# A change to a kernel

A Trainium2 kernel in Tile. Each change is traced through the code before it is run; then its result is given, and at the end why.

## The inputs

From the reference program:

~~~python
D_MODEL = 1024
BATCH = 1
SEQ = 1024
DEPTH = 1
MEM_LEN = 256
N_HEADS_MLA = 8
QK_NOPE_DIM = 64
QK_ROPE_DIM = 32
QK_HEAD_DIM = QK_NOPE_DIM + QK_ROPE_DIM
V_HEAD_DIM = 64
Q_LORA_RANK = 3 * D_MODEL // 8
KV_LORA_RANK = D_MODEL // 4
MLA_WIDTH = N_HEADS_MLA * V_HEAD_DIM
CONV_WIDTH = D_MODEL // 2
CONV_K = 3
N_HEADS_MEM = 4
MEM_HEAD_DIM = 128
MEM_WIDTH = N_HEADS_MEM * MEM_HEAD_DIM
N_BRANCH = 3
ROPE_BASE = 10000.0
Q_BLOCK = 128
EPS = 1e-6
IN_SIZES = (Q_LORA_RANK, KV_LORA_RANK, QK_ROPE_DIM,
            CONV_WIDTH, CONV_WIDTH, CONV_WIDTH,
            MEM_WIDTH,
            MLA_WIDTH, CONV_WIDTH, MEM_WIDTH,
            N_BRANCH * D_MODEL)
IN_WIDTH = sum(IN_SIZES)
kernel_name = 'hybrid_mla_shortconv_memxattn_encoder'
_drawn_inputs = setup_inputs
def setup_inputs(seed: int = 0) -> dict:
    key = jax.random.key(seed)
    ks = jax.random.split(key, 24)
    def nrm(k, shape, scale):
        return jax.random.normal(k, shape, jnp.float32) * scale
    def gain(k, shape):
        return 1.0 + 0.1 * jax.random.normal(k, shape, jnp.float32)
    x = nrm(ks[0], (BATCH, SEQ, D_MODEL), 1.0)
    mem = nrm(ks[1], (BATCH, MEM_LEN, D_MODEL), 1.0)
    offset = jax.random.randint(ks[2], (BATCH, 1), 0, 1024, dtype=jnp.int32)
    positions = jnp.arange(SEQ, dtype=jnp.int32)[None, :] + offset
    return {
        'x': x,
        'mem': mem,
        'positions': positions,
        'norm_g': gain(ks[3], (DEPTH, D_MODEL)),
        'w_in': nrm(ks[4], (DEPTH, D_MODEL, IN_WIDTH), D_MODEL ** -0.5),
        'b_gate': nrm(ks[5], (DEPTH, N_BRANCH * D_MODEL), 0.1),
        'q_norm_g': gain(ks[6], (DEPTH, Q_LORA_RANK)),
        'w_uq': nrm(ks[7], (DEPTH, Q_LORA_RANK, N_HEADS_MLA * QK_HEAD_DIM), Q_LORA_RANK ** -0.5),
        'kv_norm_g': gain(ks[8], (DEPTH, KV_LORA_RANK)),
        'w_ukv': nrm(ks[9], (DEPTH, KV_LORA_RANK, N_HEADS_MLA * (QK_NOPE_DIM + V_HEAD_DIM)), KV_LORA_RANK ** -0.5),
        'q_head_g': gain(ks[10], (DEPTH, QK_HEAD_DIM)),
        'k_head_g': gain(ks[11], (DEPTH, QK_HEAD_DIM)),
        'conv_w': nrm(ks[12], (DEPTH, CONV_K, CONV_WIDTH), CONV_K ** -0.5),
        'conv_b': nrm(ks[13], (DEPTH, CONV_WIDTH), 0.1),
        'mem_norm_g': gain(ks[14], (DEPTH, D_MODEL)),
        'w_mkv': nrm(ks[15], (DEPTH, D_MODEL, 2 * MEM_WIDTH), D_MODEL ** -0.5),
        'mem_q_g': gain(ks[16], (DEPTH, MEM_HEAD_DIM)),
        'mem_k_g': gain(ks[17], (DEPTH, MEM_HEAD_DIM)),
        'w_br_attn': nrm(ks[18], (DEPTH, MLA_WIDTH, D_MODEL), MLA_WIDTH ** -0.5),
        'w_br_conv': nrm(ks[19], (DEPTH, CONV_WIDTH, D_MODEL), CONV_WIDTH ** -0.5),
        'w_br_mem': nrm(ks[20], (DEPTH, MEM_WIDTH, D_MODEL), MEM_WIDTH ** -0.5),
        'w_out': nrm(ks[21], (DEPTH, D_MODEL, D_MODEL), D_MODEL ** -0.5),
    }
def setup_inputs(seed=0):
    import zlib
    import numpy as np
    out = dict(_drawn_inputs(seed))
    spreads = {}
    factors = {'b_gate': 4.716,
     'q_norm_g': 8.0,
     'kv_norm_g': 8.0,
     'q_head_g': 8.0,
     'k_head_g': 8.0,
     'mem_norm_g': 8.0,
     'mem_q_g': 8.0,
     'mem_k_g': 8.0,
     'conv_b': 6.672}
    for name, (base, spread) in spreads.items():
        noise = np.random.default_rng([zlib.crc32(name.encode()), seed]).standard_normal(out[name].shape)
        drawn = base * np.exp(spread * noise) if base else spread * noise
        out[name] = __import__('jax').numpy.asarray(drawn.astype(out[name].dtype))
    for name, factor in factors.items():
        out[name] = (out[name] * factor).astype(out[name].dtype)
    return out
~~~

## The kernel

This version passes the check below. Parts that the changes do not touch are left out, as marked.

~~~python
from contextlib import ExitStack
import numpy as np
import concourse.bass as bass
import concourse.tile as tile
from concourse import mybir
from concourse.masks import make_identity
F32 = mybir.dt.float32
F32R = mybir.dt.float32r
I32 = mybir.dt.int32
AF = mybir.ActivationFunctionType
ALU = mybir.AluOpType
AX = mybir.AxisListType
PSUM = bass.MemoryType.PSUM
P = 128
S = 1024
D = 1024
TB = S // P
KT = D // P
M = 256
H = 8
DN, DR, DH, DV = 64, 32, 96, 64
QL, KL = 384, 256
HM, DM = 4, 128
EPS = 1e-6
MAGIC = 12582912.0
NB = 256
# ... lines 27 to 38 left out
class K:
# ... lines 40 to 43 left out
    def split(self, raw, hi, lo, eng="P", eng_lo=None):
        nc = self.nc
        eng_lo = eng_lo or eng
        if eng == "P":
            nc.gpsimd.tensor_scalar(out=hi, in0=raw, scalar1=1.0, scalar2=1.0, op0=ALU.mult, op1=ALU.mult)
        elif eng == "A":
            nc.scalar.copy(hi, raw)
        else:
            nc.vector.tensor_copy(hi, raw)
        e = nc.gpsimd if eng_lo == "P" else nc.vector
        e.tensor_tensor(out=lo, in0=raw, in1=hi.bitcast(F32), op=ALU.subtract)
    def evac(self, ps, hi, lo, scale=None):
        nc = self.nc
        if scale is None:
            nc.scalar.copy(hi, ps)
            nc.vector.tensor_tensor(out=lo, in0=ps, in1=hi.bitcast(F32), op=ALU.subtract)
        else:
            nc.scalar.activation(out=hi, in_=ps, func=AF.Copy, scale=scale)
            nc.vector.scalar_tensor_tensor(out=lo, in0=ps, scalar=scale, in1=hi.bitcast(F32), op0=ALU.mult, op1=ALU.subtract)
# ... lines 63 to 67 left out
    def mm3(self, out, lh, ll, rh, rl, f, e):
        mm = self.nc.tensor.matmul
        mm(out, lh, rh, start=f, stop=False)
        mm(out, lh, rl, start=False, stop=False)
        mm(out, ll, rh, start=False, stop=e)
    def pool(self, st, name, bufs=1, side="left", **k):
        return st.enter_context(self.tc.tile_pool(name=name, bufs=bufs, side=side, reuse_waits="tile", **k))
    def psum(self, st, name):
        return st.enter_context(self.tc.tile_pool(name=name, bufs=1, space=PSUM, reuse_waits="tile"))
    def run(self):
        tc, nc, a = self.tc, self.nc, self.a
        with ExitStack() as st:
            const = self.pool(st, "const")
            dram = st.enter_context(tc.tile_pool(name="dram", bufs=1, space=bass.MemoryType.DRAM))
            self.const = const
            self.ident = const.tile([P, P], F32, name="ident")
# ... lines 84 to 93 stand in the diff
                d[n] = dram.tile([P, 4, S], F32, name="d_" + n)
            for n in ("oc", "om", "oa"):
                for x in "hl":
                    d[n + x] = dram.tile([P, 4, S], F32, name="d_%s%s" % (n, x))
# ... lines 98 to 128 stand in the diff
        v.tensor_scalar_mul(t, ang, 4097.0)
        v.tensor_tensor(out=hi, in0=t, in1=ang, op=ALU.subtract)
        v.tensor_tensor(out=hi, in0=t, in1=hi, op=ALU.subtract)
        v.tensor_tensor(out=lo, in0=ang, in1=hi, op=ALU.subtract)
        flat = lambda x: x.rearrange("p a t c -> p (a t c)")
        h_, n_, f_ = flat(hl), flat(n2), flat(f2)
        for i, part in enumerate(reversed(_turn_parts())):
            v.tensor_scalar(out=n_, in0=h_, scalar1=part, scalar2=MAGIC, op0=ALU.mult, op1=ALU.add)
# ... lines 137 to 154 left out
        for i in range(2):
# ... lines 156 to 159 left out
            v.tensor_tensor(out=self.tabs[:, i, 1, :, 0, :], in0=t, in1=g2, op=ALU.mult)
            v.tensor_tensor(out=self.tabs[:, i, 1, :, 1, :], in0=sn, in1=g1, op=ALU.mult)
    def phase1(self, sr):
        tc, nc, a, d = self.tc, self.nc, self.a, self.d
        v, gp = nc.vector, nc.gpsimd
        with ExitStack() as st:
            wp = self.pool(st, "wu")
            wk = self.pool(st, "wk0")
# ... lines 168 to 174 stand in the diff
            wl = wlp.tile([P, KT, 672], F32R, name="wl")
            wkh = wp.tile([P, 2, 1024], F32R, name="wkh")
            wkl = wp.tile([P, 2, 1024], F32R, name="wkl")
            wqh = wp.tile([P, 3, 768], F32R, name="wuqh")
            wql = wp.tile([P, 3, 768], F32R, name="wuql")
            ones = wp.tile([1, P], F32, name="ones")
            gp.memset(ones, 1.0)
            X, HN, LT, KN, QN = {}, {}, {}, {}, {}
            def load_x(tb):
# ... lines 184 to 190 stand in the diff
                nc.scalar.copy(dst, t[:, :n])
            def stA(tb):
                ts = slice(tb * P, (tb + 1) * P)
                x = X.pop(tb)
                st1 = wk.tile([P, 2], F32, name="st1", bufs=3)
                xs = wk.tile([P, D], F32, name="xs")
                nc.scalar.activation(out=xs, in_=x, func=AF.Square, accum_out=st1[:, 0:1])
                self.rstd(st1[:, 1:2], st1[:, 0:1], D)
                if tb == 0:
                    v.tensor_scalar_mul(xs, x, st1[:, 1:2])
                else:
                    v.scalar_tensor_tensor(out=xs, in0=x, scalar=st1[:, 1:2], in1=gb, op0=ALU.mult, op1=ALU.mult)
                for g in range(2):
                    tr = ps.tile([P, 4, P], F32, name="tr", bufs=3)
                    for j in range(4):
                        kt = 4 * g + j
                        nc.tensor.transpose(tr[:, j, :], xs[:, kt * P:(kt + 1) * P], self.ident)
# ... lines 208 to 214 stand in the diff
                ts = slice(tb * P, (tb + 1) * P)
                pq = ps.tile([P, QL], F32, name="pq")
                pk = ps.tile([P, KL + DR], F32, name="pk")
                for kt in range(KT):
                    h_, l_ = self.hh[:, kt, ts], self.hl[:, kt, ts]
                    f, e = kt == 0, kt == KT - 1
# ... lines 221 to 231 stand in the diff
                self.rstd(s[:, 2:4], s[:, 0:2], 1.0)
                v.scalar_tensor_tensor(out=ls[:, :QL], in0=pq, scalar=s[:, 2:3], in1=gl[:, :QL], op0=ALU.mult, op1=ALU.mult)
                v.scalar_tensor_tensor(out=ls[:, QL:], in0=pk[:, :KL], scalar=s[:, 3:4], in1=gl[:, QL:], op0=ALU.mult, op1=ALU.mult)
                HN[tb] = (ls, kro, s[:, 4:5])
            def stC(tb):
                ls = HN[tb][0]
                hi = wk.tile([P, 5, P], F32R, name="lath")
                lo = wk.tile([P, 5, P], F32R, name="latl")
                for c0, n in ((0, 3), (3, 2)):
                    tr = ps.tile([P, 4, P], F32, name="tr", bufs=3)
                    for j in range(n):
                        nc.tensor.transpose(tr[:, j, :], ls[:, (c0 + j) * P:(c0 + j + 1) * P], self.ident)
                    self.evac(tr[:, :n, :], hi[:, c0:c0 + n, :], lo[:, c0:c0 + n, :])
                LT[tb] = (hi, lo)
# ... lines 246 to 254 left out
                pv = ps.tile([P, 4, 2, DV], F32, name="mm", bufs=3)
# ... lines 256 to 260 left out
                pk = ps.tile([P, H, DN], F32, name="mm", bufs=3)
                for k in range(2):
                    self.mm3(pk, hi[:, 3 + k, :], lo[:, 3 + k, :], wkh[:, k, :512], wkl[:, k, :512], k == 0, k == 1)
                kn = KN[tb] = wk.tile([P, H, DH], F32, name="kn")
# ... lines 265 to 273 left out
                qn = QN[tb] = wk.tile([P, H, DH], F32, name="qn")
# ... lines 275 to 277 left out
                    pq = ps.tile([P, 4, DH], F32, name="mm", bufs=3)
# ... lines 279 to 281 left out
                    sq = wk.tile([P, 4, DH], F32, name="qsq")
# ... lines 283 to 288 left out
                rb = wk.tile([P, H, DR], F32, name="rb")
# ... lines 290 to 295 left out
            def stE(tb):
                ts = slice(tb * P, (tb + 1) * P)
                for src, dst, i in ((KN.pop(tb), d["k"], 1), (QN.pop(tb), d["q"], 0)):
                    for g in range(2):
                        tr = ps.tile([P, 4, P], F32, name="tr", bufs=3)
                        for j in range(4):
                            nc.tensor.transpose(tr[:DH, j, :], src[:, 4 * g + j, :], self.ident)
                        t = wk.tile([DH, 4, 2, P], F32R, name="qkt", bufs=2)
                        self.evac(tr[:DH], t[:, :, 0, :], t[:, :, 1, :], self.hg[:, i:i + 1])
                        for x in range(2):
                            nc.sync.dma_start(dst[4 * g:4 * g + 4, :, x, ts].rearrange("h d s -> d h s"), t[:, :, x, :].bitcast(F32))
            def load_w(src, hi, lo, n, e1="P", e2="P", q=None):
                raw = wk.tile([P, D], F32, name="raw", bufs=4)
# ... lines 309 to 364 stand in the diff
    def dense(self, items):
        nc = self.nc
        wp = self.wp
# ... lines 368 to 381 stand in the diff
        split(0)
# ... lines 383 to 393 stand in the diff
            for hf in range(2):
                c = slice(hf * 512, hf * 512 + 512)
                o = self.ps.tile([P, 512], F32, name="mm", bufs=3)
                for k in range(KT):
                    w1, w2 = wh[:, k * P:(k + 1) * P], wl[:, k * P:(k + 1) * P]
                    mm(o, w1, self.hh[:, k, c], start=k == 0, stop=False)
                    yield
                    mm(o, w1, self.hl[:, k, c], start=False, stop=False)
                    yield
                    mm(o, w2, self.hh[:, k, c], start=False, stop=k == KT - 1)
                    if k == KT - 1:
                        fin(hf, c, o)
                    yield
        return body
    def pull(self, n=10 ** 9):
        for _ in range(n):
            try:
                next(self.gen)
            except StopIteration:
                return
            self.pulled += 1
    def pull_to(self, n):
        self.pull(n - self.pulled)
    def conv_items(self, wk):
        nc, a, d, v = self.nc, self.a, self.d, self.nc.vector
        items = []
        for c in range(4):
# ... lines 421 to 438 left out
            def f_g(hf, cs, o, T=T, c=c):
                t = T["t"]
                if hf == 0:
                    T["sg"] = wk.tile([P, S], F32, name="csg", bufs=1)
                sg = T["sg"]
                nc.scalar.activation(out=sg[:, cs], in_=o, func=AF.Sigmoid)
                v.tensor_tensor(out=sg[:, cs], in0=o, in1=sg[:, cs], op=ALU.mult)
                v.tensor_tensor(out=t[:, cs], in0=t[:, cs], in1=sg[:, cs], op=ALU.mult)
                if hf == 1:
                    oh = wk.tile([P, S], F32R, name="coh", bufs=1)
                    ol = wk.tile([P, S], F32R, name="col", bufs=1)
                    self.split(t, oh, ol, "A", "V")
# ... lines 451 to 457 stand in the diff
        items = []
        for c in range(4):
# ... lines 460 to 472 stand in the diff
        items = []
        for f in range(8):
            for b in range(3):
# ... lines 476 to 486 stand in the diff
        v = nc.vector
        with ExitStack() as sm:
            mp = self.pool(sm, "mp", side="right")
            mt = M // P
            self.mk = [mp.tile([P, HM, M], F32R, name="mk" + x) for x in "hl"]
            self.mv = [mp.tile([P, mt, HM * DM], F32R, name="mv" + x) for x in "hl"]
            with ExitStack() as s2:
                self.ps = self.psum(s2, "ps1")
                with ExitStack() as s3:
                    wk = self.pool(s3, "wk1", side="right")
                    conv = self.conv_items(wk)
                    mkv = self.mkv_items(wk)
# ... lines 499 to 504 stand in the diff
                    self.pull_to(192)
                    self.mem_norm(wk)
                    self.pull_to(816)
                    self.mem_kv_a(wk)
                    self.pull_to(864)
                    self.mem_kv_b(wk)
                    self.pull_to(950)
                    wq = self.pool(sm, "wqm")
                    wq_t = [wq.tile([P, KT, 512], F32R, name="wq" + x) for x in "hl"]
# ... lines 514 to 527 stand in the diff
        nc.sync.dma_start(gb, a["mem_norm_g"].partition_broadcast(P))
        for t_ in range(M // P):
            ts = slice(t_ * P, (t_ + 1) * P)
            x = wk.tile([P, D], F32, name="mx")
            nc.sync.dma_start(x, a["mem"][ts, :])
            xs = wk.tile([P, D], F32, name="mxs")
            s1 = wk.tile([P, 2], F32, name="ms1", bufs=2)
# ... lines 535 to 538 left out
            for g in range(2):
                tr = self.ps.tile([P, 4, P], F32, name="tr1", bufs=1)
# ... lines 541 to 545 left out
    def mkv_items(self, wk):
# ... lines 547 to 550 left out
        items = []
        for kt in range(KT):
            def body(wh, wl, kt=kt):
                f, e = kt == 0, kt == KT - 1
                for t_ in range(M // P):
                    ts = slice(t_ * P, (t_ + 1) * P)
                    for lhs, w, s_, e_ in ((self.mh, wh, f, False), (self.mh, wl, False, False), (self.ml, wh, False, e)):
# ... lines 558 to 564 stand in the diff
        for t_ in range(M // P):
            self.evac(self.pm[t_][:, 1, :], self.mv[0][:, t_, :], self.mv[1][:, t_, :])
            kn = wk.tile([P, HM, DM], F32, name="mkn", bufs=2)
            self.head_norm(wk, kn, self.pm[t_][:, 0, :].rearrange("p (h d) -> p h d", d=DM), HM, DM)
            self.mkn.append(kn)
    def mem_kv_b(self, wk):
        nc = self.nc
        for t_ in range(M // P):
            ts = slice(t_ * P, (t_ + 1) * P)
            tr = self.ps.tile([P, 4, P], F32, name="tr1", bufs=1)
# ... lines 575 to 586 left out
    def mem_attn(self, st, wq):
        tc, nc, a, d = self.tc, self.nc, self.a, self.d
        v, ps = nc.vector, self.ps
        mt = M // P
        sc = DM ** -0.5
        wk = self.pool(st, "wk3", bufs=2, side="right")
        QN, QT, PR, PT = {}, {}, {}, {}
        def q(tb):
            ts = slice(tb * P, (tb + 1) * P)
            pq = ps.tile([P, 512], F32, name="mm", bufs=3)
            for kt in range(KT):
                self.mm3(pq, self.hh[:, kt, ts], self.hl[:, kt, ts], wq[0][:, kt, :], wq[1][:, kt, :], kt == 0, kt == KT - 1)
            QN[tb] = wk.tile([P, HM, DM], F32, name="qn")
            self.head_norm(wk, QN[tb], pq.rearrange("p (h d) -> p h d", d=DM), HM, DM)
        def qt(tb):
            tr = ps.tile([P, 4, P], F32, name="tr", bufs=2)
# ... lines 603 to 627 left out
                tr = ps.tile([P, 2, mt, P], F32, name="tr", bufs=2)
# ... lines 629 to 632 left out
        def o(blk):
            bs = slice(blk * NB, (blk + 1) * NB)
            pts = PT.pop(blk)
            for g in range(2):
# ... lines 637 to 639 left out
                ob = wk.tile([P, 2, NB], F32, name="om", bufs=1)
                po = ps.tile([P, 2, NB], F32, name="po")
                for hh in range(2):
                    h = 2 * g + hh
                    for k in range(mt):
                        vh, vl = (x[:, k, h * DM:(h + 1) * DM] for x in self.mv)
                        self.mm3(po[:, hh, :], vh, vl, pts[g][0][:, hh, k, :], pts[g][1][:, hh, k, :], k == 0, k == mt - 1)
                v.tensor_tensor(out=ob, in0=po, in1=gm, op=ALU.mult)
                oh = wk.tile([P, 2, NB], F32R, name="omh", bufs=1)
                ol = wk.tile([P, 2, NB], F32R, name="oml", bufs=1)
                self.split(ob, oh, ol)
                nc.sync.dma_start(d["omh"][:, gs, bs], oh.bitcast(F32))
                nc.sync.dma_start(d["oml"][:, gs, bs], ol.bitcast(F32))
# ... lines 653 to 659 stand in the diff
            if i and i % 2 == 0:
                o(i // 2 - 1)
            qt(i)
            self.pull(10)
            sm(i)
        self.pull(30)
        t(TB - 1)
        self.pull(15)
        o(TB // 2 - 1)
    def mla(self, st, sh):
        tc, nc, a, d = self.tc, self.nc, self.a, self.d
        v, ps = nc.vector, self.ps
# ... lines 672 to 675 left out
        wk = self.pool(st, "wk5", bufs=2, side="right")
        HD, PR, PT = {}, {}, {}
        cur = {}
        def load(h):
            if h >= H:
                return
            q = kp.tile([DH, 2, S], F32R, name="q")
            k = kp.tile([DH, 2, S], F32R, name="k")
            vv = kp.tile([P, TB, 2 * DV], F32R, name="v")
            nc.sync.dma_start(q.bitcast(F32), d["q"][h])
            nc.sync.dma_start(k.bitcast(F32), d["k"][h])
            nc.sync.dma_start(vv.bitcast(F32), d["v"][:, :, h, :])
            HD[h] = (q, k, vv)
# ... lines 689 to 711 left out
                tr = ps.tile([P, 4, P], F32, name="tr", bufs=2)
# ... lines 713 to 717 left out
        def pv(u):
            h, blk = divmod(u, NBLK)
            bs = slice(blk * NB, (blk + 1) * NB)
            vv = HD[h][2]
            pth, ptl = PT.pop(u)
            po = ps.tile([P, NB], F32, name="po")
            for kb in range(TB):
                nc.tensor.matmul(po, vv[:, kb, :], pth[:, kb, :], start=kb == 0, stop=False)
                nc.tensor.matmul(po, vv[:, kb, :], ptl[:, kb, :], start=False, stop=kb == TB - 1)
# ... lines 727 to 735 stand in the diff
            v.tensor_tensor(out=o[a0:a0 + 64, bs], in0=po[a0:a0 + 64, :], in1=tmp[a0:a0 + 64, :], op=ALU.add)
            if od == 1:
# ... lines 738 to 748 stand in the diff
        sm(0)
        for i in range(N):
            if i % TB == TB - 4 and i // TB >= 1:
# ... lines 752 to 876 stand in the diff
    import concourse.bacc as bacc
    from concourse.bass_utils import run_bass_kernel_spmd
    nc = bacc.Bacc("TRN2", target_bir_lowering=False, num_devices=1)
    arrays, aps = {}, {}
    for name, arr in layout(inputs).items():
        assert arr.shape == _SHAPES[name]
        arrays["in_" + name] = arr
# ... lines 884 to 890 left out
~~~

## The check

Each version is built for the chip and then run in the instruction-level simulator with its race detector on. The run must end, and the outputs must be finite and agree with the reference within bounds. A version can fail by a data race, a semaphore race, a deadlock, NaN or inf, wrong values, a read of memory that it has not written, or a refusal by the build. The simulator fills memory that was never written with NaN and refuses most reads of bytes that still belong to an earlier tile. Tile gives a tile its slot at its first write; tiles of one tag take their slots in the order in which the code first writes them, while other ready work may be reordered; a deadlock over slots is found when the kernel is built.

## Change 1, to the kernel above

~~~diff
--- before.py
+++ after.py
@@ -84,10 +84,10 @@
             make_identity(nc, self.ident)
             self.nhalf = const.tile([P, 8], F32, name="nhalf")
             nc.gpsimd.memset(self.nhalf, -0.5)
-            self.hg = const.tile([DH, 2], F32, name="hg")
-            self.bg = const.tile([P, 24], F32, name="bg")
-            self.cw = const.tile([P, 4, 4], F32, name="cw")
-            self.mg = const.tile([P, 2], F32, name="mg")
+            sm = self.small = const.tile([P, 132], F32, name="small")
+            self.gc, self.bg = sm[:, 0:8], sm[:, 8:32]
+            self.cw = sm[:, 32:48].rearrange("p (c k) -> p c k", k=4)
+            self.mg, self.hg = sm[:, 48:50], sm[:DH, 50:52]
             d = self.d = {}
             d["r"] = dram.tile([8, P, 3, S], F32, name="d_r")
             for n in ("ga", "gm"):
@@ -98,31 +98,28 @@
             for n in "qk":
                 d[n] = dram.tile([H, DH, 2, S], F32, name="d_" + n)
             d["v"] = dram.tile([P, TB, H, 2 * DV], F32, name="d_v")
-            with ExitStack() as sh:
+            self.st = st
+            self.s_o = st.enter_context(ExitStack())
+            with ExitStack() as s2:
+                sh = st.enter_context(ExitStack())
                 hp = self.pool(sh, "hT")
                 self.hh = hp.tile([P, KT, S], F32R, name="hh")
                 self.hl = hp.tile([P, KT, S], F32R, name="hl")
-                with ExitStack() as s2:
-                    self.phase1(s2)
-                    self.phase2(s2, sh)
+                self.phase1(st)
+                self.phase2(s2, sh)
             self.phase3(st)
-    def rope_tables(self, pool):
+    def rope_tables(self, pool, big):
         nc, a, v = self.nc, self.a, self.nc.vector
         sh = [P, TB, 16]
         self.tabs = pool.tile([P, 2, 2, TB, 2, 16], F32, name="tabs")
         pos = pool.tile([P, TB], I32, name="pos")
-        nc.scalar.dma_start(pos, a["positions"])
-        inv = pool.tile([P, 16], F32, name="inv")
-        nc.scalar.dma_start(inv, a["inv_freq"].partition_broadcast(P))
-        gr = pool.tile([P, 2, DR], F32, name="gr")
-        nc.scalar.dma_start(gr[:, 0, :], a["q_head_g"][DN:].partition_broadcast(P))
-        nc.scalar.dma_start(gr[:, 1, :], a["k_head_g"][DN:].partition_broadcast(P))
+        nc.sync.dma_start(pos, a["positions"])
+        inv = self.small[:, 52:68]
+        gr = self.small[:, 68:132].rearrange("p (i d) -> p i d", d=DR)
         posf = pool.tile([P, TB], F32, name="posf")
         v.tensor_copy(posf, pos)
         ang, t = (pool.tile(sh, F32, name="r%d" % i) for i in range(2))
-        hl = pool.tile([P, 2, TB, 16], F32, name="rhl")
-        n2 = pool.tile([P, 2, TB, 16], F32, name="rn")
-        f2 = pool.tile([P, 2, TB, 16], F32, name="rf")
+        hl, n2, f2 = (big[:, i * 256:(i + 1) * 256].rearrange("p (a t c) -> p a t c", a=2, c=16) for i in range(3))
         hi, lo = hl[:, 0], hl[:, 1]
         f, n = f2[:, 0], n2[:, 0]
         v.tensor_tensor(out=ang, in0=posf.unsqueeze(2).broadcast_to(sh), in1=inv.unsqueeze(1).broadcast_to(sh), op=ALU.mult)
@@ -168,7 +165,6 @@
             sl = st.enter_context(ExitStack())
             wlp = self.pool(sl, "wlat", side="right")
             ps = self.psum(st, "ps0")
-            gc = wp.tile([P, KT], F32, name="gc")
             gb = wp.tile([P, D], F32, name="gb")
             gl = wp.tile([P, QL + KL], F32, name="gl")
             wh = wlp.tile([P, KT, 672], F32R, name="wh")
@@ -184,7 +180,7 @@
                 X[tb] = wk.tile([P, D], F32, name="raw", bufs=4)
                 for hf in range(2):
                     c = slice(hf * 512, hf * 512 + 512)
-                    (nc.sync if hf else nc.scalar).dma_start(X[tb][:, c], a["x"][tb * P:(tb + 1) * P, c])
+                    nc.sync.dma_start(X[tb][:, c], a["x"][tb * P:(tb + 1) * P, c])
             def bcast(dst, row, n):
                 t = ps.tile([P, 512], F32, name="mm", bufs=3)
                 nc.tensor.matmul(t[:, :n], ones, row, start=True, stop=True)
@@ -208,7 +204,7 @@
                     if tb == 0:
                         for j in range(4):
                             kt = 4 * g + j
-                            self.evac(tr[:, j, :], self.hh[:, kt, ts], self.hl[:, kt, ts], gc[:, kt:kt + 1])
+                            self.evac(tr[:, j, :], self.hh[:, kt, ts], self.hl[:, kt, ts], self.gc[:, kt:kt + 1])
                     else:
                         self.evac(tr, self.hh[:, 4 * g:4 * g + 4, ts], self.hl[:, 4 * g:4 * g + 4, ts])
             def stB(tb):
@@ -221,11 +217,11 @@
                     for lhs, w, s_, e_ in ((h_, wh, f, False), (h_, wl, False, False), (l_, wh, False, e)):
                         nc.tensor.matmul(pq, lhs, w[:, kt, :QL], start=s_, stop=e_)
                         nc.tensor.matmul(pk, lhs, w[:, kt, QL:], start=s_, stop=e_)
-                kro = wk.tile([P, 4, DR], F32, name="kro", bufs=2)
+                kro = wk.tile([P, 4, DR], F32, name="kro", bufs=3)
                 kp = kro[:, 0, :]
                 nc.scalar.copy(kp, pk[:, KL:])
                 s = wk.tile([P, 5], F32, name="st2", bufs=3)
-                ls = wk.tile([P, QL + KL], F32, name="ls")
+                ls = wk.tile([P, QL + KL], F32, name="ls", bufs=2)
                 nc.scalar.activation(out=ls[:, :QL], in_=pq, func=AF.Square, scale=QL ** -0.5, accum_out=s[:, 0:1])
                 nc.scalar.activation(out=ls[:, QL:], in_=pk[:, :KL], func=AF.Square, scale=KL ** -0.5, accum_out=s[:, 1:2])
                 nc.scalar.activation(out=kro[:, 1, :], in_=kp, func=AF.Square, accum_out=s[:, 4:5])
@@ -309,56 +305,57 @@
                 (q or nc.sync).dma_start(raw[:, :n], src)
                 self.split(raw[:, :n], hi, lo, e1, e2)
             load_x(0)
-            nc.scalar.dma_start(gc, a["norm_gc"])
-            rows = [wk.tile([P, D], F32, name="raw", bufs=4) for _ in range(2)]
-            nc.scalar.dma_start(rows[0][0:1, :], a["norm_g"].unsqueeze(0))
-            nc.scalar.dma_start(rows[1][0:1, :QL], a["q_norm_g"].unsqueeze(0))
-            nc.scalar.dma_start(rows[1][0:1, QL:QL + KL], a["kv_norm_g"].unsqueeze(0))
+            nc.sync.dma_start(self.small, a["small"])
             stA(0)
-            self.rope_tables(wp)
+            split = ["AV", "PP", "AV", "AV", "PP", "AV", "AV", "AP"]
             for kt in range(KT):
-                load_w(a["w_lat"][:, kt, :], wh[:, kt, :], wl[:, kt, :], 672, "A", "V" if kt % 2 else "P")
-                if kt == 0:
-                    for c in range(2):
-                        bcast(gb[:, c * 512:c * 512 + 512], rows[0][0:1, c * 512:c * 512 + 512], 512)
-                    bcast(gl[:, :QL], rows[1][0:1, :QL], QL)
-                    bcast(gl[:, QL:], rows[1][0:1, QL:QL + KL], KL)
+                load_w(a["w_lat"][:, kt, :], wh[:, kt, :], wl[:, kt, :], 672, *split[kt])
                 if kt == 3:
                     load_x(1)
+            rows = [wk.tile([P, H, DH], F32, name=n).rearrange("p h d -> p (h d)") for n in ("kn", "qn")]
+            for c in range(2):
+                nc.sync.dma_start(rows[c][0:1, :512], a["norm_g"].unsqueeze(0)[:, c * 512:c * 512 + 512])
+                bcast(gb[:, c * 512:c * 512 + 512], rows[c][0:1, :512], 512)
+            rq = wk.tile([P, 4, DH], F32, name="qsq").rearrange("p h d -> p (h d)")
+            rk = wk.tile([P, H, DR], F32, name="rb").rearrange("p h d -> p (h d)")
+            nc.sync.dma_start(rq[0:1, :], a["lat_g"].unsqueeze(0)[:, :QL])
+            nc.sync.dma_start(rk[0:1, :], a["lat_g"].unsqueeze(0)[:, QL:])
+            bcast(gl[:, :QL], rq[0:1, :], QL)
+            bcast(gl[:, QL:], rk[0:1, :], KL)
+            stB(0)
+            stA(1)
             load_x(2)
-            nc.gpsimd.memset(self.hg[DN:, :], 1.0)
-            nc.sync.dma_start(self.hg[:DN, 0:1], a["q_head_g"][:DN].unsqueeze(1))
-            nc.sync.dma_start(self.hg[:DN, 1:2], a["k_head_g"][:DN].unsqueeze(1))
+            self.rope_tables(wp, wk.tile([P, H, DH], F32, name="qn").rearrange("p h d -> p (h d)"))
             for k in range(2):
                 load_w(a["w_ukv"][:, k, :], wkh[:, k, :], wkl[:, k, :], 1024, "A", "P")
             for k in range(3):
                 load_w(a["w_uq"][:, k, :], wqh[:, k, :], wql[:, k, :], 768, "A", "P")
-            for t in range(TB):
-                if t + 3 < TB:
-                    load_x(t + 3)
-                if 0 <= t - 1:
-                    stC(t - 1)
+            for t in range(1, TB):
+                if t + 2 < TB:
+                    load_x(t + 2)
+                if t == 1:
+                    stC(0)
                 if t + 1 < TB:
                     stA(t + 1)
                 stB(t)
-                if 0 <= t - 1:
-                    stD(t - 1)
-                if 0 <= t - 2:
-                    stE(t - 2)
-            nc.sync.dma_start(self.bg, a["b_gate"])
-            nc.sync.dma_start(self.cw, a["conv_wb"])
-            nc.sync.dma_start(self.mg[:, 0:1], a["mem_q_g"].unsqueeze(1))
-            nc.sync.dma_start(self.mg[:, 1:2], a["mem_k_g"].unsqueeze(1))
+                if t >= 2:
+                    stD(t - 2)
+                    stC(t - 1)
+                if t >= 3:
+                    stE(t - 3)
             sl.close()
             self.wp = self.pool(sr, "wst", side="right")
             self.ps = ps
             self.items = self.gate_items("gm", 20)
+            self.items[0]["eng"] = self.items[1]["eng"] = "AV"
             self.gen = self.dense(self.items)
             self.pulled = 0
+            stD(TB - 2)
             stC(TB - 1)
-            stE(TB - 2)
+            stE(TB - 3)
             self.pull(12)
             stD(TB - 1)
+            stE(TB - 2)
             self.pull(36)
             stE(TB - 1)
             self.pull(24)
@@ -368,14 +365,14 @@
         raws, ws = {}, {}
         def load(i):
             if i < len(items):
-                raws[i] = wp.tile([P, 1024], F32, name="wraw", bufs=3)
-                nc.sync.dma_start(raws[i], items[i][0])
+                raws[i] = wp.tile([P, 1024], F32, name="wraw", bufs=2)
+                nc.sync.dma_start(raws[i], items[i]["src"])
         def split(i):
             if i < len(items):
-                dst = items[i][2] if len(items[i]) > 2 else None
+                dst = items[i].get("dst")
                 if dst is None:
                     dst = (wp.tile([P, 1024], F32R, name="whi", bufs=2), wp.tile([P, 1024], F32R, name="wlo", bufs=2))
-                self.split(raws.pop(i), dst[0], dst[1])
+                self.split(raws.pop(i), dst[0], dst[1], *items[i].get("eng", "P"))
                 ws[i] = dst
         load(0)
         load(1)
@@ -383,11 +380,11 @@
         i = -1
         while i + 1 < len(items):
             i += 1
+            split(i + 1)
             load(i + 2)
-            split(i + 1)
             wh, wl = ws.pop(i)
-            if items[i][1] is not None:
-                yield from items[i][1](wh, wl)
+            if "body" in items[i]:
+                yield from items[i]["body"](wh, wl)
     def feat(self, fin):
         def body(wh, wl):
             mm = self.nc.tensor.matmul
@@ -451,7 +448,7 @@
                     nc.sync.dma_start(d["och"][:, c], oh.bitcast(F32))
                     nc.sync.dma_start(d["ocl"][:, c], ol.bitcast(F32))
             for base, fin in ((4, f_c), (8, f_u), (0, f_b), (16, f_g)):
-                items.append((a["w_feat"][base + c], self.feat(fin)))
+                items.append(dict(src=a["w_feat"][base + c], body=self.feat(fin)))
         return items
     def gate_items(self, name, base):
         nc, a, d, v = self.nc, self.a, self.d, self.nc.vector
@@ -460,13 +457,13 @@
             T = {}
             def fin(hf, cs, o, T=T, c=c):
                 if hf == 0:
-                    T["sg"] = self.wp.tile([P, S], F32, name="sg", bufs=2)
+                    T["sg"] = self.wp.tile([P, S], F32, name="sg", bufs=3)
                 sg = T["sg"]
                 nc.scalar.activation(out=sg[:, cs], in_=o, func=AF.Sigmoid)
                 v.tensor_tensor(out=sg[:, cs], in0=o, in1=sg[:, cs], op=ALU.mult)
                 if hf == 1:
                     nc.sync.dma_start(d[name][:, c, :], sg)
-            items.append((a["w_feat"][base + c], self.feat(fin)))
+            items.append(dict(src=a["w_feat"][base + c], body=self.feat(fin)))
         return items
     def r_items(self):
         nc, a, d = self.nc, self.a, self.d
@@ -476,11 +473,11 @@
                 T = {}
                 def fin(hf, cs, o, T=T, f=f, b=b):
                     if hf == 0:
-                        T["sg"] = self.wp.tile([P, S], F32, name="sg", bufs=2)
+                        T["sg"] = self.wp.tile([P, S], F32, name="sg", bufs=3)
                     nc.scalar.activation(out=T["sg"][:, cs], in_=o, func=AF.Identity, bias=self.bg[:, b * 8 + f:b * 8 + f + 1])
                     if hf == 1:
                         nc.sync.dma_start(d["r"][f, :, b, :], T["sg"])
-                items.append((a["w_feat"][24 + b * 8 + f], self.feat(fin)))
+                items.append(dict(src=a["w_feat"][24 + b * 8 + f], body=self.feat(fin)))
         return items
     def phase2(self, st, sh):
         tc, nc, a, d = self.tc, self.nc, self.a, self.d
@@ -499,6 +496,8 @@
                     items = self.items
                     items += conv[:3]
                     for i, it in enumerate(conv[3:]):
+                        if 0 < i <= 8:
+                            it["eng"] = "AV"
                         items.append(it)
                         if i < 8:
                             items.append(mkv[i])
@@ -514,14 +513,58 @@
                     for i, it in enumerate(self.gate_items("ga", 12)):
                         items.append(it)
                         dst = [t[:, 2 * i:2 * i + 2, :].rearrange("p a b -> p (a b)") for t in wq_t]
-                        items.append((a["w_qmem"][:, 2 * i:2 * i + 2, :].rearrange("p a b -> p (a b)"), None, dst))
+                        items.append(dict(src=a["w_qmem"][:, 2 * i:2 * i + 2, :].rearrange("p a b -> p (a b)"), dst=dst))
                     items += self.r_items()
+                    items += self.br_items()
                     self.pull_to(1248)
             self.ps = self.psum(st, "ps2")
             self.mem_attn(sm, wq_t)
         with ExitStack() as sm:
             self.mla(sm, sh)
-        self.pull()
+    def br_items(self):
+        nc, a, d, v = self.nc, self.a, self.d, self.nc.vector
+        order = [(g, b, n) for g in range(4) for b, n in ((1, "oc"), (2, "om"), (0, "oa"))]
+        todo = [(2 * g + x, b) for g, b, _ in order for x in range(2)]
+        sigs, acc = {}, {}
+        def ahead(n):
+            while n > len(sigs) and todo:
+                f, b = todo.pop(0)
+                t = self.wp.tile([P, S], F32, name="sg", bufs=3)
+                nc.sync.dma_start(t, d["r"][f, :, b, :])
+                nc.scalar.activation(out=t, in_=t, func=AF.Sigmoid)
+                sigs[f, b] = t
+        items = []
+        for g, b, n in order:
+            def body(wh, wl, g=g, b=b, n=n):
+                mm = nc.tensor.matmul
+                rh, rl = self.o[n]
+                for x in range(2):
+                    f = 2 * g + x
+                    ahead(2)
+                    sig = sigs.pop((f, b))
+                    if b == 1:
+                        acc[f] = self.accp.tile([P, S], F32, name="acc", bufs=2)
+                    for hf in range(2):
+                        c = slice(hf * 512, hf * 512 + 512)
+                        o = self.ps.tile([P, 512], F32, name="mm", bufs=3)
+                        for k in range(4):
+                            w1, w2 = (w[:, x * 512 + k * P:x * 512 + (k + 1) * P] for w in (wh, wl))
+                            mm(o, w1, rh[:, k, c], start=k == 0, stop=False)
+                            yield
+                            mm(o, w1, rl[:, k, c], start=False, stop=False)
+                            yield
+                            mm(o, w2, rh[:, k, c], start=False, stop=k == 3)
+                            if k == 3:
+                                if b == 1:
+                                    v.tensor_tensor(out=acc[f][:, c], in0=o, in1=sig[:, c], op=ALU.mult)
+                                else:
+                                    v.tensor_tensor(out=sig[:, c], in0=o, in1=sig[:, c], op=ALU.mult)
+                                    v.tensor_tensor(out=acc[f][:, c], in0=acc[f][:, c], in1=sig[:, c], op=ALU.add)
+                                if b == 0:
+                                    self.split(acc[f][:, c], self.yh[:, f, c], self.yl[:, f, c], "A", "V")
+                            yield
+            items.append(dict(src=a["w_br"][g, b], body=body))
+        return items
     def mem_norm(self, wk):
         nc, a, v = self.nc, self.a, self.nc.vector
         gb = wk.tile([P, D], F32, name="mgb")
@@ -558,7 +601,7 @@
                         for hf in range(2):
                             nc.tensor.matmul(self.pm[t_][:, hf, :], lhs[:, kt, ts], w[:, hf * 512:hf * 512 + 512], start=s_, stop=e_)
                             yield
-            items.append((a["w_mkv"][:, kt, :], body))
+            items.append(dict(src=a["w_mkv"][:, kt, :], body=body))
         return items
     def mem_kv_a(self, wk):
         self.mkn = []
@@ -653,7 +696,7 @@
                 self.pull(6)
         for i in range(TB):
             q(i)
-            self.pull(6)
+            self.pull(6 if i else 20)
             if i:
                 t(i - 1)
                 self.pull(10)
@@ -727,9 +770,7 @@
             pr, od = divmod(h, 2)
             if od == 0 and blk == 0:
                 cur["o"] = wk.tile([P, S], F32, name="o", bufs=1)
-                cur["ga"] = wk.tile([P, S], F32, name="ga", bufs=1)
-                nc.sync.dma_start(cur["ga"], d["ga"][:, pr, :])
-            o, ga = cur["o"], cur["ga"]
+            o = cur["o"]
             a0, b0 = (0, 64) if od == 0 else (64, 0)
             tmp = wk.tile([P, NB], F32, name="otmp")
             nc.scalar.copy(tmp[a0:a0 + 64, :], po[b0:b0 + 64, :])
@@ -738,11 +779,15 @@
                 gp = nc.gpsimd
                 oh = wk.tile([P, NB], F32R, name="oah")
                 ol = wk.tile([P, NB], F32R, name="oal")
-                gp.tensor_tensor(out=o[:, bs], in0=o[:, bs], in1=ga[:, bs], op=ALU.mult)
+                ga = wk.tile([P, NB], F32, name="ga")
+                nc.sync.dma_start(ga, d["ga"][:, pr, bs])
+                gp.tensor_tensor(out=o[:, bs], in0=o[:, bs], in1=ga, op=ALU.mult)
                 self.split(o[:, bs], oh, ol)
                 nc.sync.dma_start(d["oah"][:, pr, bs], oh.bitcast(F32))
                 nc.sync.dma_start(d["oal"][:, pr, bs], ol.bitcast(F32))
         N = H * TB
+        r_end = 1248 + 24 * 48
+        IR, IB = 50, 55
         load(0)
         self.pull(36)
         load(1)
@@ -752,125 +797,96 @@
                 load(i // TB + 1)
             if i + 1 < N:
                 sm(i + 1)
-            self.pull(15)
+            if i <= IR:
+                self.pull_to(r_end - (r_end - self.pulled) * (IR - i) // (IR + 1 - i))
+            elif i >= IB:
+                self.pull_to(r_end + 48 - (r_end + 48 - self.pulled) * (N - 1 - i) // (N - i))
             if i % nj == 0 and i:
                 pv(i // nj - 1)
             t(i)
+            if i == IR:
+                sh.close()
+                self.open_out()
+        self.pull(12)
         pv(N // nj - 1)
-    def feat3(self, out, wh, wl, rh, rl, nk):
-        mm = self.nc.tensor.matmul
-        for k in range(nk):
-            f, e = k == 0, k == nk - 1
-            w1, w2 = wh[:, k * P:(k + 1) * P], wl[:, k * P:(k + 1) * P]
-            for w, r, s_, e_ in ((w1, rh, f, False), (w1, rl, False, False), (w2, rh, False, e)):
-                for hf in range(2):
-                    c = slice(hf * 512, hf * 512 + 512)
-                    mm(out[:, c], w, r[:, k, c], start=s_, stop=e_)
+    def open_out(self):
+        nc, d = self.nc, self.d
+        self.accp = self.pool(self.st, "acc")
+        opl = self.pool(self.s_o, "ol")
+        self.o = {}
+        for n in ("oc", "om"):
+            self.o[n] = [opl.tile([P, 4, S], F32R, name=n + x) for x in "hl"]
+            for k in range(4):
+                for t, x in zip(self.o[n], "hl"):
+                    nc.sync.dma_start(t[:, k, :].bitcast(F32), d[n + x][:, k, :])
     def phase3(self, st):
         tc, nc, a, d = self.tc, self.nc, self.a, self.d
         v = nc.vector
-        o = {}
+        wp = self.wp
         with ExitStack() as s2:
-            opl = self.pool(s2, "ol")
-            for n in ("oc", "om"):
-                o[n] = [opl.tile([P, 4, S], F32R, name=n + x) for x in "hl"]
-            for n in ("oc", "om"):
-                for k in range(4):
-                    for t, x in zip(o[n], "hl"):
-                        nc.sync.dma_start(t[:, k, :].bitcast(F32), d[n + x][:, k, :])
-            wp = self.pool(st, "wst6", side="right")
             yp = self.pool(st, "y", side="right")
-            yh = yp.tile([P, 8, S], F32R, name="yh")
-            yl = yp.tile([P, 8, S], F32R, name="yl")
             oap = self.pool(s2, "oa", side="right")
-            o["oa"] = [oap.tile([P, 4, S], F32R, name="oa" + x) for x in "hl"]
+            self.yh = yp.tile([P, 8, S], F32R, name="yh")
+            self.yl = yp.tile([P, 8, S], F32R, name="yl")
+            self.o["oa"] = [oap.tile([P, 4, S], F32R, name="oa" + x) for x in "hl"]
             for k in range(4):
-                for t, x in zip(o["oa"], "hl"):
+                for t, x in zip(self.o["oa"], "hl"):
                     nc.sync.dma_start(t[:, k, :].bitcast(F32), d["oa" + x][:, k, :])
-            ps = self.psum(st, "ps6")
-            br = [(1, "oc"), (2, "om"), (0, "oa")]
-            items = [(f0 + g, b, n) for f0 in range(0, 8, 2) for b, n in br for g in range(2)]
-            W = {}
-            def load(i):
-                if i >= len(items):
-                    return
-                f, b, n = items[i]
-                raw = wp.tile([P, 512], F32, name="braw", bufs=2)
-                nc.sync.dma_start(raw, a["w_br"][f, :, b * 512:(b + 1) * 512])
-                hi = wp.tile([P, 512], F32R, name="bhi", bufs=2)
-                lo = wp.tile([P, 512], F32R, name="blo", bufs=2)
-                self.split(raw, hi, lo)
-                sig = wp.tile([P, S], F32, name="sig", bufs=3)
-                nc.sync.dma_start(sig, d["r"][f, :, b, :])
-                nc.scalar.activation(out=sig, in_=sig, func=AF.Sigmoid)
-                W[i] = (hi, lo, sig)
-            load(0)
-            acc = {}
-            for i, (f, b, n) in enumerate(items):
-                load(i + 1)
-                wh, wl, sig = W.pop(i)
-                pb = ps.tile([P, S], F32, name="mm", bufs=4)
-                self.feat3(pb, wh, wl, o[n][0], o[n][1], 4)
-                if f not in acc:
-                    acc[f] = wp.tile([P, S], F32, name="acc", bufs=2)
-                    v.tensor_tensor(out=acc[f], in0=pb, in1=sig, op=ALU.mult)
-                else:
-                    v.tensor_tensor(out=sig, in0=pb, in1=sig, op=ALU.mult)
-                    v.tensor_tensor(out=acc[f], in0=acc[f], in1=sig, op=ALU.add)
-                if b == 0:
-                    self.split(acc[f], yh[:, f, :], yl[:, f, :], "A", "V")
+            ps = self.ps = self.psum(st, "ps6")
+            self.pull()
+        self.s_o.close()
         wo_p = self.pool(st, "wo")
         wo = []
         for f in range(8):
-            raw = wp.tile([P, S], F32, name="sig", bufs=3)
+            raw = wp.tile([P, S], F32, name="wraw", bufs=2)
             nc.sync.dma_start(raw, a["w_out"][:, f, :])
             hi = wo_p.tile([P, D], F32R, name="wo%dh" % f)
             lo = wo_p.tile([P, D], F32R, name="wo%dl" % f)
-            if f % 2:
-                self.split(raw, hi, lo, "A", "V")
-            else:
-                self.split(raw, hi, lo)
+            self.split(raw, hi, lo, *("AV" if f % 2 else "PP"))
             wo.append((hi, lo))
         for tb in range(TB):
             ts = slice(tb * P, (tb + 1) * P)
-            x = wp.tile([P, D], F32, name="acc", bufs=2)
+            x = self.accp.tile([P, D], F32, name="acc", bufs=2)
             nc.sync.dma_start(x, a["x"][ts, :])
-            po = ps.tile([P, D], F32, name="mm", bufs=4)
-            for f in range(8):
-                wh, wl = wo[f]
-                for lhs, w, s_, e_ in ((yh, wh, f == 0, False), (yh, wl, False, False), (yl, wh, False, f == 7)):
-                    for hf in range(2):
-                        c = slice(hf * 512, hf * 512 + 512)
-                        nc.tensor.matmul(po[:, c], lhs[:, f, ts], w[:, c], start=s_, stop=e_)
-            v.tensor_tensor(out=x, in0=po, in1=x, op=ALU.add)
-            nc.sync.dma_start(a["out"][ts, :], x)
+            for hf in range(2):
+                c = slice(hf * 512, hf * 512 + 512)
+                po = ps.tile([P, 512], F32, name="mm", bufs=3)
+                for f in range(8):
+                    self.mm3(po, self.yh[:, f, ts], self.yl[:, f, ts], wo[f][0][:, c], wo[f][1][:, c], f == 0, f == 7)
+                v.tensor_tensor(out=x[:, c], in0=po, in1=x[:, c], op=ALU.add)
+                nc.sync.dma_start(a["out"][ts, c], x[:, c])
 _SHAPES = {
-    "x": (S, D), "mem": (M, D), "positions": (P, TB), "inv_freq": (16,), "norm_g": (D,), "norm_gc": (P, KT),
-    "w_lat": (P, KT, 672), "q_norm_g": (QL,), "kv_norm_g": (KL,), "w_feat": (48, P, 1024),
-    "b_gate": (P, 24), "conv_wb": (P, 4, 4), "q_head_g": (DH,), "k_head_g": (DH,),
-    "mem_q_g": (DM,), "mem_k_g": (DM,), "mem_norm_g": (D,), "w_mkv": (P, KT, 1024),
+    "x": (S, D), "mem": (M, D), "positions": (P, TB), "small": (P, 132), "norm_g": (D,),
+    "w_lat": (P, KT, 672), "lat_g": (QL + KL,), "w_feat": (48, P, 1024),
+    "mem_norm_g": (D,), "w_mkv": (P, KT, 1024),
     "w_qmem": (P, KT, 512), "w_ukv": (P, 2, 1024), "w_uq": (P, 3, 768),
-    "w_br": (8, P, 1536), "w_out": (P, 8, 1024),
+    "w_br": (4, 3, P, 1024), "w_out": (P, 8, 1024),
 }
 def layout(i):
     i = {k: np.asarray(v)[0] for k, v in i.items()}
     w = i["w_in"].reshape(KT, P, -1)
     rows = lambda m: np.ascontiguousarray(m.transpose(1, 0, 2))
-    o = {k: i[k] for k in ("x", "mem", "norm_g", "q_norm_g", "kv_norm_g", "q_head_g", "k_head_g", "mem_q_g", "mem_k_g", "mem_norm_g")}
-    o["norm_gc"] = i["norm_g"].reshape(KT, P).T
+    o = {k: i[k] for k in ("x", "mem", "norm_g", "mem_norm_g")}
+    o["lat_g"] = np.concatenate([i["q_norm_g"], i["kv_norm_g"]])
     o["positions"] = i["positions"].reshape(TB, P).T
-    o["inv_freq"] = np.float32(10000.0) ** (-np.arange(0, DR, 2, dtype=np.float32) / np.float32(DR))
+    inv = np.float32(10000.0) ** (-np.arange(0, DR, 2, dtype=np.float32) / np.float32(DR))
+    head = np.ones((P, 2), np.float32)
+    head[:DN, 0], head[:DN, 1] = i["q_head_g"][:DN], i["k_head_g"][:DN]
+    row = lambda v: np.broadcast_to(v, (P, v.size))
+    o["small"] = np.concatenate([
+        i["norm_g"].reshape(KT, P).T, i["b_gate"].reshape(24, P).T,
+        np.concatenate([i["conv_w"], i["conv_b"][None]], 0).reshape(4, 4, P).transpose(2, 1, 0).reshape(P, 16),
+        i["mem_q_g"][:, None], i["mem_k_g"][:, None], head,
+        row(inv), row(i["q_head_g"][DN:]), row(i["k_head_g"][DN:])], axis=1)
     o["w_lat"] = rows(w[:, :, :672])
     o["w_qmem"] = rows(w[:, :, 2208:2720])
     wf = np.concatenate([w[:, :, 672:2208], w[:, :, 2720:]], axis=2)
     o["w_feat"] = wf.reshape(KT, P, 48, P).transpose(2, 1, 0, 3).reshape(48, P, 1024)
-    o["b_gate"] = i["b_gate"].reshape(24, P).T
-    o["conv_wb"] = np.concatenate([i["conv_w"], i["conv_b"][None]], 0).reshape(4, 4, P).transpose(2, 1, 0)
     o["w_mkv"] = rows(i["w_mkv"].reshape(KT, P, HM, 2, DM).transpose(0, 1, 3, 2, 4).reshape(KT, P, 1024))
     o["w_ukv"] = rows(i["w_ukv"].reshape(2, P, H, 2, 64).transpose(0, 1, 3, 2, 4).reshape(2, P, 1024))
     o["w_uq"] = rows(i["w_uq"].reshape(3, P, 768))
-    br = np.stack([i["w_br_attn"], i["w_br_conv"], i["w_br_mem"]]).reshape(3, 4, P, 8, P)
-    o["w_br"] = br.transpose(3, 2, 0, 1, 4).reshape(8, P, 1536)
+    br = np.stack([i["w_br_attn"], i["w_br_conv"], i["w_br_mem"]]).reshape(3, 4, P, 4, 2, P)
+    o["w_br"] = br.transpose(3, 0, 2, 4, 1, 5).reshape(4, 3, P, 1024)
     o["w_out"] = rows(i["w_out"].reshape(8, P, D))
     return {k: np.ascontiguousarray(o[k]) for k in _SHAPES}
 def kernel(**inputs):
~~~

### Trace

1. The diff in order.
 - Const: `hg`, `bg`, `cw`, `mg`, `gc` become views of one tile `small` [P,132], which also holds `inv` and `gr`.
 - Scopes: `s_o` and `sh` go on the outer stack. `phase1(st)` puts `wst` there.
 - `rope_tables` borrows a `qn` tile for its scratch.
 - Phase 1: `kro` bufs 3, `ls` bufs 2, gain rows in `kn`/`qn`/`qsq`/`rb`, all loads on sync, and a deeper stage skew.
 - `dense`: dict items, `wraw` bufs 2, split before load. `sg` bufs 3.
 - Phase 3's branch work becomes generator items in `br_items`.
 - `mla`: `ga` per block, `pull_to` schedule, `sh.close()` and `open_out` at i = 50.
 - Phase 3 drains the generator. `w_br`'s layout changes, and small arrays are packed into `small` and `lat_g`.

2. `small`: the layout concatenates 8 + 24 + 16 + 1 + 1 + 2 + 16 + 32 + 32 = 132 columns. The views are 0:8, 8:32, 32:48, 48:50, 50:52, 52:68 and 68:132, in the same order. `head` is ones below row DN, replacing the memset. The `cw` data is transposed to (P, c, k), as `p (c k)` reads it. The DMA is issued before `stA(0)`, the first reader of `gc`, so each view has its writer first.

3. Borrowed rows. `kn` and `qn` are 768 wide and 512 columns are used. `qsq` is 4·96 = 384 = QL and `rb` is 8·32 = 256 = KL. Each row 0 is DMA-written before `bcast`, and `lat_g` is q gains then kv gains. `gb` is filled before `stA(1)` and `gl` before `stB(0)`. The rope scratch uses 3·256 = 768 columns of a new `qn` tile, after the gain row was read and before `stD(0)` writes its own. `tabs` is written in `rope_tables`, before any `stD`; the printed part of `stB` uses `pq`, `pk` and `gl`.

4. `raw`, four slots. X1 is loaded at kt = 3 and read only in `stA(1)`, after the kt = 7 load. Does that stall? X1 holds one slot while the weight raws, released by their splits, cycle through the others. No split waits for `stA(1)`, so there is no cycle.

5. The skew. At t = 2 the order is `stB(2)`, `stD(0)`, `stC(1)`. At t = 3 it is `stB(3)`, `stD(1)`, `stC(2)`, `stE(0)`.
 - `kro` and `st2`: tiles 0, 1, 2 are live when `stB(2)` runs before `stD(0)`, and three slots hold them.
 - `ls`: `stB(t)` comes before `stC(t-1)`, needing two, and two exist.
 - `lath`: `stC(1)` follows `stD(0)`, so one slot suffices.

6. Can `stD(1)` and `stE(0)` deadlock over `kn` and `qn`, one slot each? `stD(1)` needs `kn` released by `stE(0)`, later in the code. `stC(2)` transposes into two `tr` tiles, but its evacuation waits for `lath`, hence for `stD(1)`. `stE(0)` must take `tr` after those two tiles. With `tr` bufs 3, the third slot is free. `stE(0)` runs its four tiles through it one at a time, with `qkt` drained by DMA. That frees `kn` and `qn` for `stD(1)`. Nothing in `stE(0)` needs `stC(2)` to evacuate. The tail `stD(6)`, `stC(7)`, `stE(5)` has the same shape and drains the same way.

7. `dense`. After `load(0)`, `load(1)`, `split(0)`, trip i = 0 splits 1 and loads 2 into raw 0's slot; trip 1 splits 2 and loads 3. Two slots suffice. `*"P"` gives one argument and `*"AV"` gives two. Is a load skipped because `items` was still short? At 72 pulls i = 1, and `load(3)` lies inside the four gm items. At 950 the current item spans 912 to 960 and two remain, so `load(i + 2)` has already hit the last. Bodyless `w_qmem` items are split before the preceding body yields, so `wq_t` is complete at 1248.

8. Counts: 4·48 + 16·48 + 8·12 + 4·48 = 1248, and 24 r items bring 2400 = `r_end`. At i = 50, `pull_to(r_end - ...*0//1)` reaches 2400 exactly. The last r matmul and its `fin` precede that yield, so every printed read of `hh`/`hl` is emitted before `sh.close()`. `open_out` then opens `acc` and `ol`. `och`/`omh` were written in phase 2.

9. Branch items. Each yields 2·2·4·3 = 48. Item 0 (`oc`) runs from i = 55 to 63, ending at 2448. `pull(12)` finishes exactly one half of item 1 (`om`), its `fin` included, so no PSUM tile from `ps2` stays open when that pool closes; the next tile comes from `ps6`. `oa`, `yh` and `yl` are first needed at 2496, after phase 3 has created them.

10. Tags: `ahead(2)` keeps at most two `sg` tiles in `sigs`, popped in `todo` order. `acc` holds f = 2g and 2g + 1, and frees each after its b = 0 split. The accumulate and split are per half, in program order. `r` rows were written by r items that precede in code, and Tile tracks that dependency.

11. `w_br` is reshaped (3, k, P, g, x, P) and transposed (3,0,2,4,1,5), giving [g, b][p, x·512 + k·128 + m], as the body indexes. Each half of the output is one [P,512] accumulation group through `mm3`, one 2 KiB bank, as the Trainium skill's PSUM page requires. Gating with `ga` is per block on all 128 partitions, as before.

12. Space in phase 3, bytes: `acc` 8192, `ol` 65536, `wst` 8192 + 8192 + 8192 + 12288 = 36864, `y` 65536, `oa` 32768, total 208896. Visible const is 512 + 32 + 528, making 209968. The Trainium skill's SBUF page gives about 208 KiB usable, 212992, so about 3 KB remains. In phase 1, `ls` and `kro` add 3072, which three removed rope tiles of 1024 return. In `mla`, 64 KiB becomes 72 and `ga` falls from 4 to 2; the total there cannot be formed, since `wk5` is partly left out.

13. Pool order on the left: const, hT, then after `sh.close()` acc, ol; `s_o.close()` removes `ol` before `wo`. That nests. The side of `kp` lies in left-out lines; the printed `mla` and `mem_attn` working pools are on the right, which leaves hT on top at i = 50.

14. Weighing: no printed line gives a wrong byte or a cycle. The riskiest access is the `ol`/`acc` writes over `hh`/`hl` midway through `mla`, closed by `pull_to` reaching exactly 2400 first. The remaining risk is a build refusal over space or pool order in `mla`. The forecast is a pass.

Verdict before the run: it passes the check (chance of passing: 83 in 100).

### Result

The version passed the check.

## Why change 1 passed

A near version read memory that it had not written, or went out of bounds:

~~~text
RuntimeError: Attempt to read data for sbuf tensor gl_98 (id: 12) accessed memory that's uninitialized
~~~

From that version to this one:

~~~diff
--- before.py
+++ after.py
@@ -317,10 +317,12 @@
                 nc.sync.dma_start(rows[c][0:1, :512], a["norm_g"].unsqueeze(0)[:, c * 512:c * 512 + 512])
                 bcast(gb[:, c * 512:c * 512 + 512], rows[c][0:1, :512], 512)
+            rq = wk.tile([P, 4, DH], F32, name="qsq").rearrange("p h d -> p (h d)")
+            rk = wk.tile([P, H, DR], F32, name="rb").rearrange("p h d -> p (h d)")
+            nc.sync.dma_start(rq[0:1, :], a["lat_g"].unsqueeze(0)[:, :QL])
+            nc.sync.dma_start(rk[0:1, :], a["lat_g"].unsqueeze(0)[:, QL:])
+            bcast(gl[:, :QL], rq[0:1, :], QL)
+            bcast(gl[:, QL:], rk[0:1, :], KL)
             stB(0)
             stA(1)
-            rows = [wk.tile([P, H, DH], F32, name=n).rearrange("p h d -> p (h d)") for n in ("kn", "qn")]
-            nc.sync.dma_start(rows[0][0:1, :640], a["lat_g"].unsqueeze(0))
-            bcast(gl[:, :QL], rows[0][0:1, :QL], QL)
-            bcast(gl[:, QL:], rows[0][0:1, QL:QL + KL], KL)
             load_x(2)
             self.rope_tables(wp, wk.tile([P, H, DH], F32, name="qn").rearrange("p h d -> p (h d)"))
~~~

The easiest place to break is the move of the gain rows into borrowed tiles, because `gl` is now filled later than it used to be, while `stB(0)`, which reads it, has moved earlier. `stB` multiplies by `in1=gl[:, :QL]` and `in1=gl[:, QL:]`, so both `bcast(gl...)` calls must come before `stB(0)` in code order. They do: `rq` and `rk` are taken from `qsq` and `rb`, filled from `a["lat_g"]`, broadcast, and only then does `stB(0)` follow. The widths fit: 4·96 = 384 and 8·32 = 256.

The near version called `stB(0)` and `stA(1)` first and filled `gl` afterwards, from a second `kn` row. With no earlier writer in the code there was nothing for Tile to order the read after, and the simulator stopped at tensor `gl_98` as uninitialized. The message names that tensor but not the reading instruction; the `stB(0)` multiply is the likely one. The rule that decides it is the check's own: a read must follow a write of those bytes.

Of the other risks, `hh`/`hl` are given up only after `pull_to` reaches 1248 + 24·48 = 2400, and `small` is loaded before `stA(0)`.

On a chip. No chip run of this version is shown, and a pass in the simulator leaves that open.

The trace in hindsight. The forecast was right. Step 3 decided it: it put the `gl` broadcasts before `stB(0)`, the very order that the near version lacked. Step 9 is loose in one clause: `pull(12)` runs one `hf` group, 12 of item 1's 48 yields, so a quarter of the item and not half, and the branch body has no `fin`, since its evacuation stands inline before the yield; its conclusion that no PSUM tile stays open holds. The recounts hold: 132 columns, 1248 and 2400 pulls, 48 yields per branch item, 208896 and 209968 bytes. Step 12 could not form the `mla` total, and step 13 rested on left-out lines for the side of `kp`; the pass settles both doubts for the build. The slot cycle over `kn`, `qn` and `lath` in step 6 is likewise settled, since Tile would have found a deadlock while building.

To carry over. When a load or broadcast of a constant row is moved later, or its staging tile is changed, in a kernel whose first stage call is also moved earlier, find the first call that reads the filled tile and check that every column range is written before it in code order.
